# A change to a kernel

A Trainium2 kernel in Tile for eight cores. Each change is traced through the code before it is run; then its result is given, and at the end why.

## The inputs

From the reference program:

~~~python
D_MODEL = 1024
BATCH = 1
SEQ = 1024
DEPTH = 1
N_META = 16
BLK = 128
WINDOW = 128
ROPE_THETA = 10000.0
EPS = 1e-6
NEG_INF = -1e30
SWA_HQ = 8
SWA_HKV = 2
SWA_G = SWA_HQ // SWA_HKV
SWA_DH = 64
DIFF_H = 8
DIFF_DQ = 32
DIFF_DV = 2 * DIFF_DQ
IN_WIDTHS = (SWA_HQ * SWA_DH, SWA_HKV * SWA_DH, SWA_HKV * SWA_DH,
             DIFF_H * 2 * DIFF_DQ, DIFF_H * 2 * DIFF_DQ, DIFF_H * DIFF_DV)
IN_WIDTH = 2304
MIX_WIDTH = SWA_HQ * SWA_DH + DIFF_H * DIFF_DV
N_EXPERTS = 32
TOP_K = 4
D_FF = D_MODEL
SWIGLU_LIMIT = 7.0
SWIGLU_ALPHA = 1.702
MOE_BLK = 128
kernel_name = "hymba_swa_sink_diffattn_gptoss_moe"
_drawn_inputs = setup_float32
def setup_float32(seed: int = 0) -> dict:
    key = jax.random.key(0)
    ks = jax.random.split(key, 24)
    f32 = jnp.float32
    def nrm(k, shape, s):
        return jax.random.normal(k, shape, f32) * s
    def gain(k, shape):
        return 1.0 + 0.05 * jax.random.normal(k, shape, f32)
    return {
        "x": nrm(ks[0], (BATCH, SEQ, D_MODEL), 1.0),
        "meta_tokens": nrm(ks[1], (N_META, D_MODEL), 1.0),
        "g_attn": gain(ks[2], (DEPTH, D_MODEL)),
        "w_in": nrm(ks[3], (DEPTH, D_MODEL, IN_WIDTH), D_MODEL ** -0.5),
        "g_q_swa": gain(ks[4], (DEPTH, SWA_DH)),
        "g_k_swa": gain(ks[5], (DEPTH, SWA_DH)),
        "g_q_diff": gain(ks[6], (DEPTH, DIFF_DQ)),
        "g_k_diff": gain(ks[7], (DEPTH, DIFF_DQ)),
        "sink_swa": nrm(ks[8], (DEPTH, SWA_HQ), 0.5),
        "lambda_q1": nrm(ks[9], (DEPTH, DIFF_DQ), 0.1),
        "lambda_k1": nrm(ks[10], (DEPTH, DIFF_DQ), 0.1),
        "lambda_q2": nrm(ks[11], (DEPTH, DIFF_DQ), 0.1),
        "lambda_k2": nrm(ks[12], (DEPTH, DIFF_DQ), 0.1),
        "g_diff_head": gain(ks[13], (DEPTH, DIFF_DV)),
        "w_out": nrm(ks[14], (DEPTH, MIX_WIDTH, D_MODEL), MIX_WIDTH ** -0.5),
        "g_ffn": gain(ks[15], (DEPTH, D_MODEL)),
        "w_router": nrm(ks[16], (DEPTH, D_MODEL, N_EXPERTS), D_MODEL ** -0.5),
        "b_router": nrm(ks[17], (DEPTH, N_EXPERTS), 0.01),
        "w_mlp1": nrm(ks[18], (DEPTH, N_EXPERTS, D_MODEL, 2 * D_FF), D_MODEL ** -0.5),
        "b_mlp1": nrm(ks[19], (DEPTH, N_EXPERTS, 2 * D_FF), 0.02),
        "w_mlp2": nrm(ks[20], (DEPTH, N_EXPERTS, D_FF, D_MODEL), D_FF ** -0.5),
        "b_mlp2": nrm(ks[21], (DEPTH, N_EXPERTS, D_MODEL), 0.02),
    }
def setup_float32(seed=0):
    import zlib
    import numpy as np
    out = dict(_drawn_inputs(seed))
    spreads = {}
    factors = {'g_q_swa': 5.522,
     'g_k_swa': 3.717,
     'sink_swa': 8.0,
     'lambda_q2': 3.492,
     'b_mlp1': 5.73,
     'b_mlp2': 6.584}
    for name, (base, spread) in spreads.items():
        noise = np.random.default_rng([zlib.crc32(name.encode()), seed]).standard_normal(out[name].shape)
        drawn = base * np.exp(spread * noise) if base else spread * noise
        out[name] = __import__('jax').numpy.asarray(drawn.astype(out[name].dtype))
    for name, factor in factors.items():
        out[name] = (out[name] * factor).astype(out[name].dtype)
    return out
def setup_inputs():
    return {k: jnp.asarray(v).astype(jnp.bfloat16) for k, v in setup_float32(0).items()}
~~~

## The kernel

This version passes the check below. Parts that the changes do not touch are left out, as marked.

~~~python
import math
import numpy as np
import ml_dtypes
import concourse.bass as bass
from concourse import mybir
F32 = mybir.dt.float32
F16 = mybir.dt.float16
BF16 = mybir.dt.bfloat16
I32 = mybir.dt.int32
U32 = mybir.dt.uint32
OP = mybir.AluOpType
ACTF = mybir.ActivationFunctionType
AX = mybir.AxisListType.X
EPS = 1e-6
T = 1024
D = 1024
W = 256
# ... lines 18 to 35 left out
def kernel(tc, ins, outs):
    nc = tc.nc
    A = lambda k: ins[k][:]
    x = ins["x"][0]
    meta = ins["meta_tokens"][:, :]
    w_in = ins["w_in"][0]
    w_out = ins["w_out"][0]
    ident = np.eye(128, dtype=np.float32)
    ii, jj = np.meshgrid(np.arange(128), np.arange(128), indexing="ij")
    c_bf = np.concatenate(
        [ident, np.where(jj >= ii, 0.0, -1e30), np.where(jj <= ii, 0.0, -1e30)], axis=1
    ).astype(ml_dtypes.bfloat16)
    c_16 = np.concatenate(
        [ident, (ii < jj).astype(np.float32), np.broadcast_to(np.arange(128, dtype=np.float32), (128, 128)),
# ... lines 50 to 62 stand in the diff
    tokid = (np.arange(8)[None, None, :] * 128 + np.arange(128)[:, None, None] + np.zeros((1, 4, 1))).reshape(128, 32)
    c_32 = np.concatenate(
        [np.broadcast_to(reset.reshape(1, 32), (128, 32)), tokid,
         1024.0 + np.arange(128)[:, None], np.full((128, 64), -0.5), np.broadcast_to(np.arange(32.0), (128, 32)),
         1024.0 + np.arange(128)[:, None] + 128.0 * (np.arange(8)[None, :] % 2),
         np.broadcast_to(keyc, (128, 64)), np.eye(128, 32)],
        axis=1,
    ).astype(np.float32)
    d_rope = nc.inline_tensor(_rope_tables(), name="c_rope")
# ... lines 72 to 78 stand in the diff
    gated = nc.dram_tensor("gated", [1, 64], F16)
    pid = nc.sync.partition_id()
    per = tc.alloc_tile_pool(name="per", bufs=1)
    wps = [tc.alloc_tile_pool(name="wp0", bufs=1, side="right")]
    def ptile(shape, dt, name):
        return per.tile(shape, dt, name=name)
# ... lines 85 to 91 stand in the diff
    creset, ctok, cdump = c32[:, 0:32], c32[:, 32:64], c32[:, 64:65]
    cmh, ciota, cdump8 = c32[:, 65:129], c32[:, 129:161], c32[:, 161:169]
    ckey, cid32 = c32[:, 169:233], c32[:, 233:265]
# ... lines 95 to 101 stand in the diff
    gffn = ptile([128, D], BF16, "gffn")
    mixT = ptile([128, 8, 128], F16, "mixT")
    mixR = ptile([128, 8, 128], F16, "mixR")
    atp = tc.alloc_tile_pool(name="atp", bufs=1)
    ap1 = tc.alloc_tile_pool(name="ap1", bufs=1)
    ap2 = tc.alloc_tile_pool(name="ap2", bufs=2)
    psA = tc.alloc_tile_pool(name="psA", bufs=1, space=bass.MemoryType.PSUM)
    class Queue:
        last = None
        def dma_start(self, **kw):
            if self.last is None:
                r = nc.sync.dma_start(**kw)
            else:
                with tc.issue_after(self.last):
                    r = nc.sync.dma_start(**kw)
            self.last = r.ins
            return r
    sy = Queue()
    sy.dma_start(out=x_own[:], in_=x[bass.ds(pid * 128, 128), :])
    sy.dma_start(out=cbf[:], in_=d_bf[:, :])
    vrow = ap1.tile([8, 128], BF16, name="vrow")
    sy.dma_start(out=vrow[:], in_=A("g_attn").rearrange("o (t p) -> (o t) p", p=128))
    wcol = ap1.tile([128, 8, 2304], BF16, name="wcol")
    def load_cols(c0, n):
        sy.dma_start(out=wcol[:, :, c0:c0 + n], in_=w_in[:, c0:c0 + n].rearrange("(t p) f -> p t f", p=128))
    load_cols(0, 768)
    rope = ap1.tile([128, 2, 48], F32, name="rope")
    sy.dma_start(out=rope[:].rearrange("p a b -> p (a b)"), in_=d_rope[bass.ds(pid * 128, 128), :])
    ropem = ap1.tile([48, 2, 48], F32, name="ropem")
    sy.dma_start(out=ropem[:].rearrange("p a b -> p (a b)"), in_=d_rope[1024:1072, :])
    grow = ap1.tile([128, 192], BF16, name="grow")
    for dst, k, n in ((0, "g_q_diff", 32), (32, "g_q_swa", 64), (96, "g_k_diff", 32), (128, "g_k_swa", 64)):
        sy.dma_start(out=grow[:, dst:dst + n], in_=ins[k][0].partition_broadcast(128))
    xm = ap1.tile([48, D], BF16, name="xm")
    nc.gpsimd.memset(xm[:], 0.0)
    sy.dma_start(out=xm[0:16, :], in_=meta)
    sy.dma_start(out=xm[32:48, :], in_=meta)
    load_cols(768, 512)
    load_cols(1280, 512)
    sy.dma_start(out=c16[:], in_=d_16[:, :])
    load_cols(1792, 512)
    kv = pid // 4
    wm = ap1.tile([128, 8, 256], BF16, name="wm")
    for dst, off in ((0, pid * 64 + 1280), (64, kv * 64 + 512), (128, pid * 64 + 1792), (192, kv * 64 + 640)):
        sy.dma_start(out=wm[:, :, dst:dst + 64], in_=w_in[:, bass.ds(off, 64)].rearrange("(t p) f -> p t f", p=128))
    lamb = ap1.tile([128, 4, 32], BF16, name="lamb")
    for i, k in enumerate(("lambda_q1", "lambda_k1", "lambda_q2", "lambda_k2")):
        sy.dma_start(out=lamb[:, i, :], in_=ins[k][0].partition_broadcast(128))
    gdh = ap1.tile([128, 1], BF16, name="gdh")
    nc.gpsimd.memset(gdh[:], 1.0)
    sy.dma_start(out=gdh[64:128, :], in_=ins["g_diff_head"][0].unsqueeze(1))
    ghs = ap1.tile([128, 1], F32, name="ghs")
    nc.gpsimd.memset(ghs[:], 1.0)
    nc.gpsimd.memset(ghs[64:128, :], 1.0 - (0.8 - 0.6 * math.exp(-0.3 * 0)))
    sinkb = ap1.tile([128, 1], BF16, name="sinkb")
# ... lines 157 to 164 stand in the diff
    def load_w1(b, ev):
        w1 = wps[b].tile([128, 8, 2048], BF16, name="w1")
        for q in range(4):
            sy.dma_start(out=w1[:, 2 * q:2 * q + 2, :],
                         in_=ins["w_mlp1"][0, bass.ds(ev, 1), q * 256:(q + 1) * 256, :].rearrange("e (t p) f -> p (e t) f", p=128))
        return w1
    def load_w2(b, ev):
        w2 = wps[b].tile([128, 8, 1024], BF16, name="w2")
        for q in range(2):
            sy.dma_start(out=w2[:, 4 * q:4 * q + 4, :],
                         in_=ins["w_mlp2"][0, bass.ds(ev, 1), q * 512:(q + 1) * 512, :].rearrange("e (t p) f -> p (e t) f", p=128))
        return w2
    send = atp.tile([128, 8, 386], F16, name="send")
    recv = atp.tile([128, 8, 386], F16, name="recv")
    QT = atp.tile([128, 1024], F16, name="QT")
    KZ = atp.tile([128, 3, 1024], F16, name="KZ")
    KM = atp.tile([128, 48], F16, name="KM")
    KaM = atp.tile([128, 16], F16, name="KaM")
    vm = atp.tile([48, 129], F16, name="vm")
    zt = per.tile([128, D], F16, name="zt")
# ... lines 185 to 195 left out
    def x_terms(xt, n, col, tag):
# ... lines 197 to 207 left out
        sx2 = ap1.tile([128, 3], F32, name=f"sx{tag}")
        nc.vector.tensor_scalar(sx2[:n, 0:1], ssx[:n, col:col + 1], EPS / D, EPS * EPS, OP.mult, OP.add)
        nc.vector.tensor_scalar(sx2[:n, 1:2], ssx[:n, col:col + 1], 1.0 / D, EPS, OP.mult, OP.add)
        nc.scalar.activation(sx2[:n, 1:2], sx2[:n, 1:2], ACTF.Sqrt)
        nc.vector.reciprocal(sx2[:n, 2:3], sx2[:n, 1:2])
        return hi, lo, sx2
    xh, xl, sxx = x_terms(x_own, 128, 0, "o")
    def tables(rp, n, tag):
        tcs = ap1.tile([n, 2, 192], F32, name=f"tcs{tag}")
        for base in (0, 96):
            for off, fo, hf in ((0, 0, 16), (32, 16, 32)):
                b = base + off
                g = grow[:n, b:b + 2 * hf].rearrange("p (b d) -> p b d", d=hf)
                nc.gpsimd.tensor_tensor(tcs[:, 0, b:b + 2 * hf].rearrange("p (b d) -> p b d", d=hf), g,
# ... lines 222 to 228 stand in the diff
        eng = nc.gpsimd if n == 128 else nc.vector
        sq = ap2.tile([128, 512], F32, name="sq")[:].rearrange("p (h d) -> p h d", d=hd)
        nc.scalar.activation(sq[:n, :nh], src, ACTF.Square)
        ss = ap2.tile([128, 16], F32, name="ss")
# ... lines 233 to 246 stand in the diff
        pp = psA.tile([128, 512], F32, name="pp", tag="g", bufs=3)
        ops = [(t, dt) for t in terms for dt in range(8)]
        for i, (t, dt) in enumerate(ops):
            nc.tensor.matmul(pp[:, 0:n], t[:, dt, :], wcol[:, dt, c0:c0 + n], start=i == 0, stop=i == len(ops) - 1)
        return pp
    p_qa = proj(0, 512, (xh, xl))
    norm_rope(p_qa[:].rearrange("p (h d) -> p h d", d=64), 128, 8, 64, sxx, tcs_o, 32,
              lambda t1, t2: nc.vector.tensor_tensor(send[:, :, 64:128], t1[:, :8], t2[:, :8], OP.add))
    p_ka = proj(512, 256, (xh, xl))
    def put_ka(t1, t2):
        b4 = lambda t: _bc(t[:, 0:2, :].unsqueeze(2), [128, 2, 4, 64])
        nc.vector.tensor_tensor(send[:, :, 192:256].rearrange("p (k r) d -> p k r d", r=4), b4(t1), b4(t2), OP.add)
    norm_rope(p_ka[:, 0:128].rearrange("p (h d) -> p h d", d=64), 128, 2, 64, sxx, tcs_o, 128, put_ka)
    nc.scalar.activation(send[:, :, 321:385].rearrange("p (k r) d -> p k r d", r=4),
# ... lines 261 to 268 left out
    norm_rope(p_kd[:].rearrange("p (h d) -> p h d", d=32), 128, 16, 32, sxx, tcs_o, 96,
              lambda t1, t2: nc.vector.tensor_tensor(o2v(128), h2(t1), h2(t2), OP.add))
    p_vd = proj(1792, 512, (xh,))
    nc.scalar.activation(send[:, :, 256:320], p_vd[:].rearrange("p (h d) -> p h d", d=64), ACTF.Copy, scale=sxx[:, 2:3])
    with tc.collective(replica_groups=GROUP, shared_outs=[recv[:]], sems=1) as cc:
        cc.remote_dma_broadcast_einops(recv[:], send[:], remote_sem=cc.sems[0], rearrange="R p S f -> S p R f")
        cc.wait_inc(cc.sems[0], 16, acquire=[recv[:]])
    mh, ml, sxm = x_terms(xm, 48, 1, "m")
    pm = psA.tile([48, 256], F32, name="pm", tag="m")
    for i, (t, dt) in enumerate([(t, dt) for t in (mh, ml) for dt in range(8)]):
        nc.tensor.matmul(pm[:], t[:, dt, :], wm[:, dt, :], start=i == 0, stop=i == 15)
    kmt = ap1.tile([48, 128], F16, name="kmt")
    norm_rope(pm[:, 0:64].rearrange("p (h d) -> p h d", d=32), 48, 2, 32, sxm, tcs_m, 96,
              lambda t1, t2: nc.vector.tensor_tensor(kmt[:, 0:64].rearrange("p (h d) -> p h d", d=32),
                                                     t1[:48, 0:2], t2[:48, 0:2], OP.add))
    norm_rope(pm[:, 64:128].rearrange("p (h d) -> p h d", d=64), 48, 1, 64, sxm, tcs_m, 128,
# ... lines 285 to 296 stand in the diff
    nc.vector.tensor_tensor(lprod[:], lv[:, :, 0, :], lv[:, :, 1, :], OP.mult)
# ... lines 298 to 304 stand in the diff
    nc.vector.tensor_scalar(nlam[:], nlam[:], -lam_init, None, OP.add)
    nc.vector.tensor_scalar(gvec[:], gdh[:], ghs[:, 0:1], None, OP.mult)
    sinkf = atp.tile([128, 2], F32, name="sinkf")
    nc.vector.tensor_copy(sinkf[:, 0:1], sinkb[:])
# ... lines 309 to 314 stand in the diff
                     in_=w_out[half * 512:(half + 1) * 512, :].rearrange("(r d) f -> d r f", d=64))
    sy.dma_start(out=wr[:], in_=ins["w_router"][0].rearrange("(t p) e -> p t e", p=128))
# ... lines 317 to 326 stand in the diff
    nc.gpsimd.tensor_copy(ctok16[:], ctok)
    mixed = atp.tile([128, 8, 128], F16, name="mixed")
    negM = atp.tile([128, 8], F32, name="negM")
    rsum = ap1.tile([128, 8], F32, name="rsum")
    esink = ap1.tile([128, 8], F32, name="esink")
    for half in range(2):
        js = slice(half * 512, half * 512 + 512)
        tq = psA.tile([128, 4, 128], F16, name="tq", tag="o", bufs=2)
        tk = psA.tile([128, 4, 128], F16, name="tk", tag="st"[half])
        for r in range(4):
            nc.tensor.transpose(tk[:, r, :], recv[:, half * 4 + r, 128:256], id16)
        for r in range(4):
            nc.tensor.transpose(tq[:, r, :], recv[:, half * 4 + r, 0:128], id16)
        nc.vector.tensor_copy(KZ[0:32, 0, js], tk[0:32].rearrange("p r t -> p (r t)"))
        nc.scalar.copy(KZ[32:64, 1, js], tk[32:64].rearrange("p r t -> p (r t)"))
        nc.scalar.copy(QT[:, js], tq[:].rearrange("p r t -> p (r t)"))
        nc.vector.tensor_copy(KZ[64:128, 2, js], tk[64:128].rearrange("p r t -> p (r t)"))
    def swa(j):
# ... lines 345 to 360 left out
        nc.scalar.activation(P[:, 0:nk + 16], s_ps[:, 0:nk + 16], ACTF.Exp, bias=negM[:, j:j + 1], scale=0.125,
                             accum_out=rsum[:, j:j + 1])
# ... lines 363 to 371 left out
        for b in range(nb):
            nc.tensor.matmul(o_ps[:], PTs[:, b, :], recv[:, lo + b, 321:385], start=b == 0, stop=False)
        nc.tensor.matmul(o_ps[:], PTs[0:16, 3, :], vm[0:16, 65:129], start=False, stop=True)
        den = ap2.tile([128, 1], F32, name="den")
        nc.vector.tensor_tensor(den[:], esink[:, j:j + 1], rsum[:, j:j + 1], OP.add)
        nc.vector.reciprocal(den[:], den[:])
        nc.vector.tensor_scalar(mixed[:, j, 0:64], o_ps[:], den[:], None, OP.mult)
    for c in range(2):
        qs = slice(c * 512, (c + 1) * 512)
        PT = ap2.tile([128, 8, 2, 512], F16, name="PT")
        ov = [psA.tile([128, 4, 65], F32, name="o2", tag="o", bufs=2) for part in range(2)]
        def pv(kt):
            for part in range(2):
                for qt in range(4):
                    nc.tensor.matmul(ov[part][:, qt, :], PT[:, kt, part, qt * 128:(qt + 1) * 128], recv[:, kt, 256:321],
                                     start=False, stop=kt == 7, skip_group_check=True)
# ... lines 388 to 399 stand in the diff
                        nc.tensor.matmul(ov[part][:, qt, :], PTm[part * 32:part * 32 + 16, qt * 128:(qt + 1) * 128],
                                         vm[part * 32:part * 32 + 16, 0:65], start=qt == 0, stop=False,
                                         skip_group_check=True)
            else:
                pv(kt - 1)
# ... lines 405 to 410 stand in the diff
        nc.vector.tensor_scalar(rc[:, 1, :], rc[:, 1, :], nlam[:], None, OP.mult)
        od = ap2.tile([128, 2, 4, 64], F32, name="od")
        for part in range(2):
            nc.vector.tensor_tensor(od[:, part], ov[part][:, :, 0:64], _bc(rc[:, part, :].unsqueeze(2), [128, 4, 64]), OP.mult)
        nc.vector.tensor_tensor(od[:, 0], od[:, 0], od[:, 1], OP.add)
        nc.vector.tensor_tensor(od[:, 1], od[:, 0], od[:, 0], OP.mult)
        vs = ap2.tile([128, 4], F32, name="vs")
        nc.vector.tensor_reduce(vs[:], od[:, 1], axis=AX, op=OP.add)
# ... lines 419 to 424 stand in the diff
            nc.tensor.transpose(mt[:, qt, :], mixed[:, c * 4 + qt, :], id16)
        nc.vector.tensor_scalar(mixT[:, c * 4:c * 4 + 4, :], mt[:], gvec[:], None, OP.mult)
    with tc.collective(replica_groups=GROUP, shared_outs=[mixR[:]], sems=1) as cc:
        cc.remote_dma_broadcast_einops(mixR[:], mixT[:], remote_sem=cc.sems[0], rearrange="R p S f -> S p R f")
        cc.wait_inc(cc.sems[0], 16, acquire=[mixR[:]])
    psA.release()
# ... lines 431 to 446 stand in the diff
    for hf in range(2):
        nc.tensor.matmul(mps[hf][:], idb, x_own[:, hf * 512:(hf + 1) * 512], start=True, stop=False)
    for hf in range(2):
        for r in range(8):
            nc.tensor.matmul(mps[hf][:], mixR[:, r, :], wo[:, r, hf * 512:(hf + 1) * 512], start=False, stop=r == 7)
        nc.scalar.activation(junk2[:], mps[hf][:], ACTF.Square, accum_out=ssh[:, hf:hf + 1])
    nc.vector.tensor_tensor(ssh[:, 2:3], ssh[:, 0:1], ssh[:, 1:2], OP.add)
    nc.vector.tensor_scalar(ssh[:, 2:3], ssh[:, 2:3], 1.0 / D, EPS, OP.mult, OP.add)
    nc.gpsimd.tensor_tensor(ssh[:, 3:4], ssh[:, 2:3], cmh[:, 0:1], OP.pow)
    vtp = psM.tile([128, 8, 128], F16, name="vtp", tag="xp")
    vT = bp1.tile([128, 8, 128], F16, name="vT")
    for hf in range(2):
        cs = slice(hf * 512, (hf + 1) * 512)
        nc.vector.scalar_tensor_tensor(v16[:, cs], mps[hf][:], ssh[:, 3:4], gffn[:, cs], OP.mult, OP.mult)
        for dt in range(hf * 4, hf * 4 + 4):
            nc.tensor.transpose(vtp[:, dt, :], v16[:, dt * 128:(dt + 1) * 128], id16)
        nc.scalar.copy(vT[:, hf * 4:hf * 4 + 4, :], vtp[:, hf * 4:hf * 4 + 4, :])
    lgp = yps[0][:, 0:32]
# ... lines 465 to 472 stand in the diff
        lg = bp1.tile([128, 32], F32, name="lg")
        nc.vector.tensor_copy(lg[:], lgp)
        top = bp1.tile([128, 8], F32, name="top")
        tix = bp1.tile([128, 8], U32, name="tix")
# ... lines 477 to 480 left out
        nc.scalar.activation(ex[:], lg[:], ACTF.Exp, bias=ntop[:])
# ... lines 482 to 484 left out
        nc.vector.tensor_tensor(sel[:], _bc(ciota.unsqueeze(1), [128, 4, 32]), _bc(tixf[:].unsqueeze(2), [128, 4, 32]), OP.is_equal)
        selm = bp1.tile([128, 32], F32, name="selm")
        nc.vector.tensor_reduce(selm[:], sel[:].rearrange("p k e -> p e k"), axis=AX, op=OP.add)
        gs = bp1.tile([128, 1], F32, name="gs")
        nc.vector.scalar_tensor_tensor(ex[:], ex[:], 1.0, selm[:], OP.mult, OP.mult, accum_out=gs[:])
        nc.vector.reciprocal(gs[:], gs[:])
        gate_t = bp1.tile([128, 32], F32, name="gate_t")
        nc.vector.tensor_scalar(gate_t[:], ex[:], gs[:], None, OP.mult)
# ... lines 493 to 498 stand in the diff
    gidx = bp1.tile([128, 4, 8], U32, name="gidx")
# ... lines 500 to 505 stand in the diff
        nc.vector.tensor_reduce(Gsel[:, k, :], gm[:], axis=AX, op=OP.add)
    def slots(k0, K):
        n = K * 8
        col = 64 + k0 * 16
        gflat = Gsel[:, k0:k0 + K, :].rearrange("p e r -> p (e r)")
        m16 = bp1.tile([128, n], F16, name=f"m16_{k0}")
        nc.vector.tensor_scalar(m16[:], gflat, 0.0, None, OP.is_gt)
        cp1, cp0 = yps[0][:, col:col + n], yps[0][:, col + n:col + 2 * n]
        nc.tensor.matmul(cp1, ones16, m16[:], start=True, stop=True)
        nc.tensor.matmul(cp0, tri16, m16[:], start=True, stop=True)
        big = bp1.tile([128, n], F32, name=f"big{k0}")
        nc.vector.tensor_scalar(big[:], m16[:], -4096.0, 4096.0, OP.mult, OP.add)
        G16 = bp1.tile([128, n], F16, name=f"G16_{k0}")
# ... lines 519 to 537 left out
        for i in range(K):
            k = k0 + i
            Am = bp1.tile([128, 8, 128], F16, name="Am", tag="Am", bufs=2)
            nc.vector.tensor_tensor(Am[:], _bc(iota16.unsqueeze(1), [128, 8, 128]),
                                    _bc(dmf[:, 1, i * 8:i * 8 + 8].unsqueeze(2), [128, 8, 128]), OP.is_equal)
            tabp = psM.tile([128, 24], F32, name="tabp", tag="bp", bufs=2)
# ... lines 544 to 548 left out
            nc.vector.tensor_scalar(sx[:, k], tab[:, k, 2, :], -1.0, 1.0, OP.mult, OP.add)
            nc.vector.tensor_tensor(sx[:, k], sx[:, k], _bc(cdump, [128, 8]) if k < 3 else cdump8, OP.mult)
            nc.vector.tensor_tensor(sidx[:, k], sx[:, k], tab[:, k, 0, :], OP.add)
        ntot = incl[:].rearrange("p (e r) -> p e r", r=8)[:, :, 7]
        nc.vector.tensor_copy(ovf[:, k0:k0 + K], ntot)
        for p in range(4):
# ... lines 555 to 562 stand in the diff
    nc.tensor.matmul(call, ones16, mall[:], start=True, stop=True)
    cnt = bp1.tile([128, 32], F32, name="cnt")
    nc.vector.tensor_reduce(cnt[:], call.rearrange("p (r e) -> p e r", e=32), axis=AX, op=OP.add)
    key = bp1.tile([128, 32], F32, name="key")
    nc.vector.tensor_tensor(key[:], cnt[:], ckey[:, 0:32], OP.mult)
    nc.vector.tensor_tensor(key[:], key[:], ckey[:, 32:64], OP.add)
    colv = bp1.tile([32, 4], F32, name="colv")
    j32 = bp1.tile([32, 32], F32, name="j32")
    nc.vector.scalar_tensor_tensor(j32[:], key[0:32], 1.0, cid32[0:32], OP.mult, OP.mult, accum_out=colv[:, 0:1])
    nc.vector.scalar_tensor_tensor(j32[:], cnt[0:32], 1.0, cid32[0:32], OP.mult, OP.mult, accum_out=colv[:, 1:2])
    nc.vector.scalar_tensor_tensor(j32[:], key[0:32], colv[:, 0:1], ones16[0:32, 0:32], OP.is_gt, OP.mult, accum_out=colv[:, 2:3])
    perm = bp1.tile([32, 32], F16, name="perm")
    nc.vector.tensor_scalar(perm[:], ciota[0:32], colv[:, 2:3], None, OP.is_equal)
    ccol = bp1.tile([32, 128], F16, name="ccol")
    nc.vector.tensor_scalar(ccol[:], ones16[0:32, :], colv[:, 1:2], None, OP.mult)
    nc.tensor.matmul(yps[1][:, 256:288], ccol[:], perm[:], start=True, stop=True)
    nc.tensor.matmul(yps[1][:, 288:320], pidx16[0:32, :], perm[:], start=True, stop=True)
# ... lines 580 to 586 stand in the diff
    myr = bp1.tile([128, 1], F32, name="myr")
    oh8 = bp1.tile([128, 8], F32, name="oh8")
# ... lines 589 to 631 stand in the diff
                nc.tensor.transpose(xp[:, dt, :], xg[:, dt * 128:(dt + 1) * 128], id16)
# ... lines 633 to 639 stand in the diff
        nc.vector.tensor_copy(vec[:], vp[:])
        nc.vector.tensor_scalar(vec[:, 8:16], vec[:, 8:16], 1.0, None, OP.add)
        nv = nc.tensor.value_load(cnti[0:1, k:k + 1, p:p + 1].rearrange("p a b -> p (a b)"), min_val=1, max_val=W)
        rg = nc.tensor.shape_register(k)
        nc.tensor.move_shape([rg], [[(1, nv)]])
        H = bp2.tile([128, 8, W], BF16, name="H")
        gl = bp2.tile([128, 8, W], F16, name="gl", bufs=1)
        sg = bp2.tile([128, 8, W], F16, name="sg", bufs=1)
        ln = bp2.tile([128, 8, W], F16, name="ln", bufs=1)
        for ft in range(8):
            mp = mps[turn[0] % 3]
# ... lines 651 to 683 left out
        if not last:
            for dt in range(8):
                mlp2(dt)
            for s in range(2):
                back(s, 0, 8, acc[:, :], False)
        else:
            for h in range(2):
                for c in range(2):
                    cs = slice(c * 256, (c + 1) * 256)
                    for m in (4, 2, 1):
                        nc.vector.tensor_tensor(rcv[h][:, 0:m, cs], rcv[h][:, 0:m, cs], rcv[h][:, m:2 * m, cs], OP.add)
                    hs = h_sb[:, h * 512 + c * 256:h * 512 + (c + 1) * 256]
                    nc.vector.tensor_tensor(hs, hs, rcv[h][:, 0, cs], OP.add)
            for h in range(2):
                for dt in range(h * 4, h * 4 + 4):
# ... lines 699 to 710 stand in the diff
                                                   rearrange="R (S p) f -> S p R f")
# ... lines 712 to 717 stand in the diff
            cc.remote_dma_broadcast_einops(rcv[h][:], acc2[h][0:T, :], remote_sem=cc.sems[h], rearrange="R (S p) f -> S p R f")
        for h in range(2):
            cc.wait_inc(cc.sems[h], 16, acquire=[rcv[h][:]])
    bp2.release()
    fp = tc.alloc_tile_pool(name="fp", bufs=1)
    every = [fp.tile([128, 8, 512], BF16, name=f"every{h}") for h in range(2)]
    for h in range(2):
        for r in range(8):
            nc.tensor.matmul(mps[h][:], id16, rcv[h][:, r, :], start=r == 0, stop=r == 7)
        nc.vector.tensor_tensor(fin[h][:], mps[h][:], h_sb[:, h * 512:(h + 1) * 512], OP.add)
# ... lines 728 to 733 left out
        sy.dma_start(out=outs[0][0].rearrange("(r p) f -> p r f", p=128)[:, :, h * 512:(h + 1) * 512], in_=every[h][:])
# ... lines 735 to 740 left out
~~~

## The check

Each version is built for the chip and then run in the instruction-level simulator with its race detector on. The run must end, and the outputs must be finite and agree with the reference within bounds. A version can fail by a data race, a semaphore race, a deadlock, NaN or inf, wrong values, a read of memory that it has not written, or a refusal by the build. The simulator fills memory that was never written with NaN and refuses most reads of bytes that still belong to an earlier tile. Tile gives a tile its slot at its first write; tiles of one tag take their slots in the order in which the code first writes them, while other ready work may be reordered; a deadlock over slots is found when the kernel is built.

## Change 1, to the kernel above

~~~diff
--- before.py
+++ after.py
@@ -50,13 +50,13 @@
          np.ones((128, 128), np.float32), ii.astype(np.float32)],
         axis=1,
     ).astype(np.float16)
-    own = np.zeros((8, 128, 42), np.float32)
+    own = np.zeros((8, 128, 72), np.float32)
     for c in range(8):
         own[c, :, c] = 1.0
         own[c, :, 8 + 4 * c] = 1.0
-        own[c, :, 40] = 4 * c
+        own[c, :, 40 + 4 * c + 1] = 1.0
     ei = np.arange(32)
-    is_dyn = ei % 4 != 0
+    is_dyn = ei % 4 >= 2
     keyc = np.concatenate([np.where(is_dyn, 32.0, 0.0), np.where(is_dyn, 31.0 - ei, -1.0 - ei)])
     reset = np.ones((4, 8), np.float32)
     reset[:, 0] = 0.0
@@ -72,7 +72,7 @@
     d_bf = nc.inline_tensor(c_bf, name="c_bf")
     d_16 = nc.inline_tensor(c_16, name="c_16")
     d_32 = nc.inline_tensor(c_32, name="c_32")
-    d_own = nc.inline_tensor(own.reshape(1024, 42), name="c_own")
+    d_own = nc.inline_tensor(own.reshape(1024, 72), name="c_own")
     vall = nc.dram_tensor("vall", [T, D], F16)
     acc = nc.dram_tensor("acc", [T + 128, D], F16)
     acc2 = [nc.dram_tensor(f"acc2_{h}", [T + 256, 512], F16) for h in range(2)]
@@ -85,7 +85,7 @@
     cbf = ptile([128, 384], BF16, "cbf")
     c16 = ptile([128, 640], F16, "c16")
     c32 = ptile([128, 32 + 32 + 1 + 64 + 32 + 8 + 64 + 32], F32, "c32")
-    cown = ptile([128, 42], F32, "cown")
+    cown = ptile([128, 72], F32, "cown")
     idb, mprev, mnext = cbf[:, 0:128], cbf[:, 128:256], cbf[:, 256:384]
     id16, tri16, iota16, ones16 = c16[:, 0:128], c16[:, 128:256], c16[:, 256:384], c16[:, 384:512]
     pidx16 = c16[:, 512:640]
@@ -95,7 +95,6 @@
     ctok16 = ptile([128, 32], F16, "ctok16")
     vecT = ptile([128, 8], F32, "vecT")
     x_own = ptile([128, D], BF16, "x_own")
-    wo = ptile([128, 8, D], BF16, "wo")
     h_sb = ptile([128, D], F32, "h_sb")
     wr = ptile([128, 8, 32], BF16, "wr")
     br = ptile([1, 32], BF16, "br")
@@ -157,8 +156,8 @@
     sy.dma_start(out=sinkb[:], in_=ins["sink_swa"][0].partition_broadcast(128))
     sy.dma_start(out=c32[:], in_=d_32[:, :])
     sy.dma_start(out=cown[:], in_=d_own[bass.ds(pid * 128, 128), :])
-    def load_bias(ev):
-        brow = wps[0].tile([24, 128], BF16, name="brow", bufs=2)
+    def load_bias(ev, tag="brow"):
+        brow = wps[0].tile([24, 128], BF16, name=tag, bufs=2 if tag == "brow" else 1)
         sy.dma_start(out=brow[0:16, :], in_=ins["b_mlp1"][0, bass.ds(ev, 1), :].rearrange("e (t p) -> (e t) p", p=128))
         sy.dma_start(out=brow[16:24, :], in_=ins["b_mlp2"][0, bass.ds(ev, 1), :].rearrange("e (t p) -> (e t) p", p=128))
         return brow
@@ -222,7 +221,9 @@
                                         _bc(rp[:, 0, fo:fo + hf].unsqueeze(1), [n, 2, hf]), OP.mult)
                 nc.gpsimd.tensor_tensor(tcs[:, 1, b + hf:b + 2 * hf], g[:, 0, :], rp[:, 1, fo:fo + hf], OP.mult)
                 nc.vector.scalar_tensor_tensor(tcs[:, 1, b:b + hf], g[:, 1, :], -1.0, rp[:, 1, fo:fo + hf], OP.mult, OP.mult)
-        return tcs
+        t16 = ap1.tile([n, 2, 192], F16, name=f"t16{tag}")
+        nc.gpsimd.tensor_copy(t16[:], tcs[:])
+        return tcs, t16
     tcs_o = tables(rope, 128, "o")
     tcs_m = tables(ropem, 48, "m")
     def norm_rope(src, n, nh, hd, sxr, tcs, tb, outs_):
@@ -233,14 +234,17 @@
         nc.vector.tensor_reduce(ss[:n, :nh], sq[:n, :nh], axis=AX, op=OP.add)
         nc.scalar.activation(ss[:n, :nh], ss[:n, :nh], ACTF.Sqrt, bias=sxr[:n, 0:1], scale=1.0 / hd)
         nc.vector.reciprocal(ss[:n, :nh], ss[:n, :nh])
-        qn = ap2.tile([128, 512], F32, name="qn")[:].rearrange("p (h d) -> p h d", d=hd)
+        et = F16 if hd == 32 else F32
+        tcs = tcs[1 if hd == 32 else 0]
+        eng = nc.vector if hd == 32 else eng
+        qn = ap2.tile([128, 512], et, name=f"qn{hd}")[:].rearrange("p (h d) -> p h d", d=hd)
         nc.vector.tensor_tensor(qn[:n, :nh], src, _bc(ss[:n, :nh].unsqueeze(2), [n, nh, hd]), OP.mult)
         hf = hd // 2
-        t2 = ap2.tile([128, 512], F32, name="t2")[:].rearrange("p (h d) -> p h d", d=hd)
+        t2 = ap2.tile([128, 512], et, name=f"t2{hd}")[:].rearrange("p (h d) -> p h d", d=hd)
         for o in range(2):
             eng.tensor_tensor(t2[:n, :nh, o * hf:(o + 1) * hf], qn[:n, :nh, (1 - o) * hf:(2 - o) * hf],
                                     _bc(tcs[:, 1, tb + o * hf:tb + (o + 1) * hf].unsqueeze(1), [n, nh, hf]), OP.mult)
-        t1 = ap2.tile([128, 512], F32, name="t1")[:].rearrange("p (h d) -> p h d", d=hd)
+        t1 = ap2.tile([128, 512], et, name=f"t1{hd}")[:].rearrange("p (h d) -> p h d", d=hd)
         nc.vector.tensor_tensor(t1[:n, :nh], qn[:n, :nh], _bc(tcs[:, 0, tb:tb + hd].unsqueeze(1), [n, nh, hd]), OP.mult)
         outs_(t1, t2)
     def proj(c0, n, terms):
@@ -285,12 +289,15 @@
               lambda t1, t2: nc.vector.tensor_tensor(kmt[:, 64:128].rearrange("p (h d) -> p h d", d=64),
                                                      t1[:48, 0:1], t2[:48, 0:1], OP.add))
     nc.scalar.activation(vm[:, 0:64], pm[:, 128:192], ACTF.Copy, scale=sxm[:48, 2:3])
-    nc.scalar.activation(vm[:, 65:129], pm[:, 192:256], ACTF.Copy, scale=sxm[:48, 2:3])
+    meta_last = nc.scalar.activation(vm[:, 65:129], pm[:, 192:256], ACTF.Copy, scale=sxm[:48, 2:3])
     kmp = psA.tile([128, 48], F16, name="kmp", tag="m")
     nc.tensor.transpose(kmp[:], kmt[:], id16[0:48, 0:48])
     nc.vector.tensor_copy(KM[0:32, 0:16], kmp[0:32, 0:16])
     nc.vector.tensor_copy(KM[32:64, 32:48], kmp[32:64, 32:48])
     nc.vector.tensor_copy(KaM[64:128, :], kmp[64:128, 0:16])
+    warm = psA.tile([128, 512], F32, name="warm", tag="g", bufs=3)
+    for _ in range(11):
+        nc.tensor.matmul(warm[:], id16, send[:, 0:4, 128:256], start=True, stop=True)
     gvec = atp.tile([128, 1], F32, name="gvec")
     lprod = ap1.tile([128, 2, 32], F32, name="lprod")
     lv = lamb[:].rearrange("p (a b) d -> p a b d", b=2)
@@ -298,7 +305,8 @@
     lsum = ap1.tile([128, 2], F32, name="lsum")
     nc.vector.tensor_reduce(lsum[:], lprod[:], axis=AX, op=OP.add)
     lexp = ap1.tile([128, 2], F32, name="lexp")
-    nc.scalar.activation(lexp[:], lsum[:], ACTF.Exp)
+    with tc.issue_after(meta_last.ins):
+        nc.scalar.activation(lexp[:], lsum[:], ACTF.Exp)
     nlam = atp.tile([128, 1], F32, name="nlam")
     lam_init = 0.8 - 0.6 * math.exp(-0.3 * 0)
     nc.vector.tensor_tensor(nlam[:], lexp[:, 1:2], lexp[:, 0:1], OP.subtract)
@@ -309,6 +317,20 @@
     nc.vector.tensor_scalar(sinkf[:, 1:2], sinkb[:], -1.0, None, OP.mult)
     def gate(src, col):
         sy.dma_start(out=gated[0:1, col:col + 8], in_=src)
+    gb = ap1.tile([128, 4], F32, name="gb")
+    for i, c0 in ((0, 0), (1, 96)):
+        nc.vector.tensor_reduce(gb[:, i:i + 1], grow[:, c0:c0 + 32], axis=AX, op=OP.max, apply_absolute_value=True)
+    nc.vector.tensor_tensor(gb[:, 2:3], gb[:, 0:1], gb[:, 1:2], OP.mult)
+    dscale = atp.tile([128, 1], F32, name="dscale")
+    unsafe = atp.tile([128, 1], I32, name="unsafe")
+    nc.vector.tensor_scalar(dscale[:], gb[:, 2:3], 10.0 * 32 ** -0.5, 32 ** -0.5, OP.is_le, OP.mult)
+    nc.vector.tensor_scalar(unsafe[:], gb[:, 2:3], 10.0 * 32 ** -0.5, None, OP.is_gt)
+    ap2.release()
+    ap1.release()
+    psA.release()
+    wps.append(tc.alloc_tile_pool(name="wp1", bufs=1, side="right"))
+    wop = tc.alloc_tile_pool(name="wop", bufs=1, side="right")
+    wo = wop.tile([128, 8, D], BF16, name="wo")
     gate(recv[0:1, 0, 0:8], 0)
     for half in range(2):
         sy.dma_start(out=wo[half * 64:(half + 1) * 64],
@@ -317,10 +339,8 @@
     sy.dma_start(out=br[:], in_=A("b_router"))
     sy.dma_start(out=gffn[:], in_=ins["g_ffn"][0].partition_broadcast(128))
     weights = [(load_bias(pid * 4), load_w1(0, pid * 4), load_w2(0, pid * 4))]
-    ap2.release()
-    ap1.release()
-    psA.release()
-    wps.append(tc.alloc_tile_pool(name="wp1", bufs=1, side="right"))
+    for j in range(9):
+        sy.dma_start(out=acc[j * 128:(j + 1) * 128, :], in_=zt[:])
     ap1 = tc.alloc_tile_pool(name="ap1b", bufs=1)
     ap2 = tc.alloc_tile_pool(name="ap2b", bufs=2)
     psA = tc.alloc_tile_pool(name="psA2", bufs=1, space=bass.MemoryType.PSUM)
@@ -388,12 +408,12 @@
         stm = psA.tile([128, 2, 512], F32, name="stm", tag="big", bufs=2)
         nc.tensor.matmul(stm[0:48, 0, :], KM[:], QT[:, qs], start=True, stop=True)
         PTm = ap2.tile([48, 512], F16, name="PTm")
-        nc.scalar.activation(PTm[:], stm[0:48, 0, :], ACTF.Exp, scale=32 ** -0.5)
+        nc.scalar.activation(PTm[:], stm[0:48, 0, :], ACTF.Exp, scale=dscale[0:48, :])
         for kt in range(8):
             st = psA.tile([128, 2, 512], F32, name="st", tag="big", bufs=2)
             for part in range(2):
                 nc.tensor.matmul(st[:, part, :], KZ[:, part, kt * 128:(kt + 1) * 128], QT[:, qs], start=True, stop=True)
-            nc.scalar.activation(PT[:, kt], st[:], ACTF.Exp, scale=32 ** -0.5)
+            nc.scalar.activation(PT[:, kt], st[:], ACTF.Exp, scale=dscale[:])
             if kt == 0:
                 for part in range(2):
                     for qt in range(4):
@@ -405,6 +425,10 @@
             if kt % 2 == 0:
                 swa(c * 4 + kt // 2)
         pv(7)
+        if c == 1:
+            wst = psA.tile([128, 2, 512], F32, name="wst", tag="big", bufs=2)
+            for _ in range(9):
+                nc.tensor.matmul(wst[:, 0, :], id16, PT[:, 7, 1, :], start=True, stop=True)
         rc = ap2.tile([128, 2, 4], F32, name="rc")
         for part in range(2):
             nc.vector.reciprocal(rc[:, part, :], ov[part][:, :, 64])
@@ -419,6 +443,52 @@
         nc.vector.tensor_scalar(vs[:], vs[:], 1 / 64, 1e-5, OP.mult, OP.add)
         nc.gpsimd.tensor_tensor(vs[:], vs[:], cmh[:, 0:4], OP.pow)
         nc.vector.tensor_tensor(mixed[:, c * 4:c * 4 + 4, 64:128], od[:, 0], _bc(vs[:].unsqueeze(2), [128, 4, 64]), OP.mult)
+    redo = nc.values_load(unsafe[0:1, 0:1], min_val=0, max_val=1)
+    with tc.If(redo > 0):
+        for j in range(8):
+            ob = ap2.tile([128, 2, 64], F32, name="ob")
+            for part in range(2):
+                fs = psA.tile([128, 2, 512], F32, name="fs", tag="big", bufs=2)
+                fm = psA.tile([128, 16], F32, name="fm", tag="s")
+                q = QT[:, j * 128:(j + 1) * 128]
+                for hf in range(2):
+                    nc.tensor.matmul(fs[:, hf, :], q, KZ[:, part, hf * 512:(hf + 1) * 512], start=True, stop=True)
+                nc.tensor.matmul(fm[:], q, KM[:, part * 32:part * 32 + 16], start=True, stop=True)
+                mx3 = ap2.tile([128, 4], F32, name="mx3")
+                nc.vector.tensor_reduce(mx3[:, 0:1], fs[:].rearrange("p a b -> p (a b)"), axis=AX, op=OP.max)
+                nc.vector.tensor_reduce(mx3[:, 1:2], fm[:], axis=AX, op=OP.max)
+                nc.vector.tensor_tensor(mx3[:, 2:3], mx3[:, 0:1], mx3[:, 1:2], OP.max)
+                nc.vector.tensor_scalar(mx3[:, 3:4], mx3[:, 2:3], -(32 ** -0.5), None, OP.mult)
+                fP = ap2.tile([128, 1040], F16, name="fP")
+                nc.scalar.activation(fP[:, 0:1024], fs[:].rearrange("p a b -> p (a b)"), ACTF.Exp, bias=mx3[:, 3:4],
+                                     scale=32 ** -0.5, accum_out=mx3[:, 0:1])
+                nc.scalar.activation(fP[:, 1024:1040], fm[:], ACTF.Exp, bias=mx3[:, 3:4], scale=32 ** -0.5,
+                                     accum_out=mx3[:, 1:2])
+                nc.vector.tensor_tensor(mx3[:, 2:3], mx3[:, 0:1], mx3[:, 1:2], OP.add)
+                nc.vector.reciprocal(mx3[:, 2:3], mx3[:, 2:3])
+                fT = psA.tile([128, 8, 128], F16, name="fT", tag="t")
+                fTm = psA.tile([16, 128], F16, name="fTm", tag="s")
+                for kt in range(8):
+                    nc.tensor.transpose(fT[:, kt, :], fP[:, kt * 128:(kt + 1) * 128], id16)
+                nc.tensor.transpose(fTm[:], fP[:, 1024:1040], id16)
+                fS = ap2.tile([128, 8, 128], F16, name="fS")
+                fSm = ap2.tile([16, 128], F16, name="fSm")
+                nc.vector.tensor_copy(fS[:], fT[:])
+                nc.vector.tensor_copy(fSm[:], fTm[:])
+                fo = psA.tile([128, 64], F32, name="fo", tag="o", bufs=2)
+                for kt in range(8):
+                    nc.tensor.matmul(fo[:], fS[:, kt, :], recv[:, kt, 256:320], start=kt == 0, stop=False)
+                nc.tensor.matmul(fo[:], fSm[:], vm[0:16, 0:64], start=False, stop=True)
+                if part == 1:
+                    nc.vector.tensor_tensor(mx3[:, 2:3], mx3[:, 2:3], nlam[:], OP.mult)
+                nc.vector.tensor_scalar(ob[:, part, :], fo[:], mx3[:, 2:3], None, OP.mult)
+            nc.vector.tensor_tensor(ob[:, 0, :], ob[:, 0, :], ob[:, 1, :], OP.add)
+            vr = ap2.tile([128, 1], F32, name="vr")
+            nc.vector.scalar_tensor_tensor(ob[:, 1, :], ob[:, 0, :], 1.0, ob[:, 0, :], OP.mult, OP.mult, accum_out=vr[:])
+            nc.vector.tensor_scalar(vr[:], vr[:], 1 / 64, 1e-5, OP.mult, OP.add)
+            nc.gpsimd.tensor_tensor(vr[:], vr[:], cmh[:, 0:1], OP.pow)
+            nc.vector.tensor_scalar(mixed[:, j, 64:128], ob[:, 0, :], vr[:], None, OP.mult)
+    sy.last = None
     for c in range(2):
         mt = psA.tile([128, 4, 128], F16, name="mt", tag="st"[c])
         for qt in range(4):
@@ -431,16 +501,12 @@
     ap2.release()
     ap1.release()
     atp.release()
-    gate(mixR[0:1, 0, 0:8], 8)
-    for j in range(9):
-        sy.dma_start(out=acc[j * 128:(j + 1) * 128, :], in_=zt[:])
     bp1 = tc.alloc_tile_pool(name="bp1", bufs=1)
     psM = tc.alloc_tile_pool(name="psM", bufs=1, space=bass.MemoryType.PSUM)
     mps = [psM.tile([128, 512], F32, name=f"mp{i}") for i in range(3)]
     yps = [psM.tile([128, 512], F32, name=f"yp{i}") for i in range(2)]
-    for i in range(9):
-        nc.tensor.matmul((mps[2], yps[0], yps[1])[i % 3][:], id16, mixT[:, 0:4, :].rearrange("p a b -> p (a b)"),
-                         start=True, stop=True)
+    for i in range(3):
+        nc.tensor.matmul((mps[2], yps[0], yps[1])[i][:], id16, c16[:, 0:512], start=True, stop=True)
     junk2 = bp1.tile([128, 512], F16, name="junk2")
     ssh = bp1.tile([128, 4], F32, name="ssh")
     v16 = bp1.tile([128, D], F16, name="v16")
@@ -465,8 +531,6 @@
     for dt in range(8):
         nc.tensor.matmul(lgp, vT[:, dt, :], wr[:, dt, :], start=dt == 0, stop=False)
     nc.tensor.matmul(lgp, ones16[0:1, :], br[:], start=False, stop=True)
-    for hf in range(2):
-        nc.scalar.copy(h_sb[:, hf * 512:(hf + 1) * 512], mps[hf][:])
     Gall = bp1.tile([128, 8, 32], F32, name="Gall")
     with tc.collective(replica_groups=GROUP, shared_outs=[vall[:, :], Gall[:]], sems=2) as cc:
         cc.remote_dma_broadcast_einops(vall[:, :], v16[:], remote_sem=cc.sems[0], repeat="R p f -> S (R p) f")
@@ -493,6 +557,8 @@
         cc.remote_dma_broadcast_einops(Gall[:], gate_t[:], remote_sem=cc.sems[1], repeat="R p e -> S p R e")
         cc.wait_inc(cc.sems[1], 16, acquire=[Gall[:]])
         cc.wait_inc(cc.sems[0], 16, acquire=[vall[:, :]])
+    for hf in range(2):
+        nc.scalar.copy(h_sb[:, hf * 512:(hf + 1) * 512], mps[hf][:])
     Gsel = bp1.tile([128, 4, 8], F32, name="Gsel")
     cnti = bp1.tile([128, 4, 4], I32, name="cnti")
     tab = bp1.tile([128, 4, 3, 8], F32, name="tab")
@@ -500,6 +566,7 @@
     sx = bp1.tile([128, 4, 8], F32, name="sx")
     sidx = bp1.tile([128, 4, 8], U32, name="sidx")
     ovf = bp1.tile([128, 4], F32, name="ovf")
+    ovp = bp1.tile([128, 4, 4], I32, name="ovp")
     def select(k, onehot):
         gm = bp1.tile([128, 8, 32], F32, name="gm")
         nc.vector.tensor_tensor(gm[:], Gall[:], _bc(onehot.unsqueeze(1), [128, 8, 32]), OP.mult)
@@ -555,8 +622,10 @@
             cl = bp1.tile([128, K], F32, name=f"cl{k0}_{p}")
             nc.vector.tensor_scalar(cl[:], ntot, float(-W * p), 1.0, OP.add, OP.max)
             nc.vector.tensor_scalar(cnti[:, k0:k0 + K, p], cl[:], float(W), None, OP.min)
+            nc.vector.tensor_scalar(ovp[:, k0:k0 + K, p], ntot, float(W * p), None, OP.is_gt)
     select(0, cown[:, 8:40])
-    slots(0, 1)
+    select(1, cown[:, 40:72])
+    slots(0, 2)
     mall = bp1.tile([128, 256], F16, name="mall")
     nc.vector.tensor_scalar(mall[:], Gall[:].rearrange("p r e -> p (r e)"), 0.0, None, OP.is_gt)
     call = yps[1][:, 0:256]
@@ -580,7 +649,8 @@
     srt = bp1.tile([128, 2, 32], F32, name="srt")
     nc.vector.tensor_copy(srt[:], yps[1][:, 256:320].rearrange("p (a b) -> p a b", a=2))
     load = bp1.tile([128, 8], F32, name="load")
-    nc.vector.tensor_copy(load[:], cnt[:].rearrange("p (c f) -> p c f", f=4)[:, :, 0])
+    cnt4 = cnt[:].rearrange("p (c f) -> p c f", f=4)
+    nc.vector.tensor_tensor(load[:], cnt4[:, :, 0], cnt4[:, :, 1], OP.add)
     ck = bp1.tile([128, 8], F32, name="ck")
     cm = bp1.tile([128, 8, 8], F32, name="cm")
     cr = bp1.tile([128, 8], F32, name="cr")
@@ -589,43 +659,35 @@
     eidf = bp1.tile([128, 4], F32, name="eidf")
     eidi = bp1.tile([128, 4], I32, name="eidi")
     io8 = ciota[:, 0:8]
-    for r in range(3):
+    for r in range(2):
         rs = slice(8 * r, 8 * r + 8)
         nc.vector.scalar_tensor_tensor(ck[:], load[:], 8.0, io8, OP.mult, OP.add)
         nc.vector.tensor_tensor(cm[:], _bc(ck[:].unsqueeze(2), [128, 8, 8]), _bc(ck[:].unsqueeze(1), [128, 8, 8]), OP.is_gt)
         nc.vector.tensor_reduce(cr[:], cm[:], axis=AX, op=OP.add)
         nc.vector.scalar_tensor_tensor(oh8[:], cr[:], 1.0, cown[:, 0:8], OP.mult, OP.mult, accum_out=myr[:])
         nc.vector.tensor_scalar(oh8[:], io8, myr[:], None, OP.is_equal)
-        nc.vector.scalar_tensor_tensor(oh8[:], oh8[:], 1.0, srt[:, 1, rs], OP.mult, OP.mult, accum_out=eidf[:, r + 1:r + 2])
-        nc.vector.tensor_copy(eidi[:, r + 1:r + 2], eidf[:, r + 1:r + 2])
-        if r < 2:
+        nc.vector.scalar_tensor_tensor(oh8[:], oh8[:], 1.0, srt[:, 1, rs], OP.mult, OP.mult, accum_out=eidf[:, r + 2:r + 3])
+        nc.vector.tensor_copy(eidi[:, r + 2:r + 3], eidf[:, r + 2:r + 3])
+        if r < 1:
             nc.vector.tensor_tensor(cm[:], _bc(cr[:].unsqueeze(2), [128, 8, 8]), _bc(io8.unsqueeze(1), [128, 8, 8]), OP.is_equal)
             nc.vector.tensor_tensor(cm[:], cm[:], _bc(srt[:, 0, rs].unsqueeze(1), [128, 8, 8]), OP.mult)
             nc.vector.tensor_reduce(cr[:], cm[:], axis=AX, op=OP.add)
             nc.vector.tensor_tensor(load[:], load[:], cr[:], OP.add)
-    oh = bp1.tile([128, 32], F32, name="oh")
-    for k in range(1, 4):
-        nc.vector.tensor_scalar(oh[:], ciota, eidf[:, k:k + 1], None, OP.is_equal)
-        select(k, oh[:])
-    slots(1, 3)
-    ovi = bp1.tile([128, 1], I32, name="ovi")
-    ovm = bp1.tile([128, 1], F32, name="ovm")
-    nc.vector.tensor_reduce(ovm[:], ovf[:], axis=AX, op=OP.max)
-    nc.vector.tensor_scalar(ovi[:], ovm[:], float(W), None, OP.is_gt)
     rcv = [bp1.tile([128, 8, 512], F16, name=f"rcv{h}") for h in range(2)]
+    wop.release()
     bp2 = tc.alloc_tile_pool(name="bp2", bufs=2)
     nc.scalar.activation(ssh[:, 0:1], gate_t[:, 0:1], ACTF.Sigmoid)
-    for j in range(16):
-        sy.dma_start(out=acc2[j // 8][(j % 8) * 128:(j % 8 + 1) * 128, :], in_=zt[:, 0:512])
     turn = [0, 0]
-    evs = [pid * 4]
-    for k in range(1, 4):
+    evs = [pid * 4, pid * 4 + 1]
+    gate(Gall[0:1, 0, 0:4].bitcast(F16), 8)
+    weights.append((load_bias(evs[1]), load_w1(1, evs[1]), load_w2(1, evs[1])))
+    for k in range(2, 4):
         ev = nc.sync.value_load(eidi[0:1, k:k + 1], min_val=0, max_val=31)
         evs.append(ev)
-    def gather(k, s0):
-        XT = bp2.tile([128, 8, W], BF16, name="XT")
+    def gather(k, s0, tag=""):
+        XT = bp2.tile([128, 8, W], BF16, name="XT" + tag, bufs=1 if tag else 2)
         for s in range(2):
-            xg = bp2.tile([128, D], F16, name="xg")
+            xg = bp2.tile([128, D], F16, name="xg" + tag, bufs=1 if tag else 2)
             nc.gpsimd.indirect_dma_start(xg[:], None, vall[:, :], bass.IndirectOffsetOnAxis(gidx[:, k, s0 + s:s0 + s + 1], 0))
             xp = psM.tile([128, 8, 128], F16, name="xp", tag="xp", bufs=1)
             for dt in range(8):
@@ -633,7 +695,7 @@
             nc.vector.tensor_copy(XT[:, :, s * 128:(s + 1) * 128], xp[:])
         return XT
     def expert(k, p, brow, w1, w2, XT):
-        last = k == 3
+        last = k == 3 and p == 0
         vp = psM.tile([128, 24], BF16, name="vp", tag="bp", bufs=2)
         nc.tensor.transpose(vp[:], brow[:], idb[0:24, 0:24])
         vec = bp2.tile([128, 24], F32, name="vec")
@@ -699,12 +761,25 @@
                     mlp2(dt)
                 sc = [back(s, h * 4, h * 4 + 4, acc2[h][:, :], True) for s in range(2)]
                 tc.declare_no_dep(sc[1].ins, sc[0].ins, reason="the two tiles hold different tokens and dump rows")
-    XTs = [gather(0, 0)]
+    def overflow():
+        over = nc.values_load(ovi[0:1, 0:1], min_val=0, max_val=1)
+        with tc.If(over > 0):
+            for k in range(4):
+                for p in range(1, 4 if k < 3 else 2):
+                    more = nc.values_load(ovp[0:1, k:k + 1, p:p + 1].rearrange("p a b -> p (a b)"), min_val=0, max_val=1)
+                    with tc.If(more > 0):
+                        sy.last = None
+                        expert(k, p, load_bias(evs[k], "brow_o"), load_w1(0, evs[k]), load_w2(0, evs[k]), gather(k, 2 * p, "_o"))
+        sy.last = None
+    XTs = [gather(0, 0), gather(1, 0)]
     for k in range(4):
-        if k > 0:
+        if k >= 2:
             weights.append((load_bias(evs[k]), load_w1(k % 2, evs[k]), load_w2(k % 2, evs[k])))
             XTs.append(gather(k, 0))
         if k == 3:
+            for j in range(16):
+                sy.dma_start(out=acc2[j // 8][(j % 8) * 128:(j % 8 + 1) * 128, :], in_=zt[:, 0:512])
+            overflow()
             with tc.collective(replica_groups=GROUP, shared_outs=[rcv[0][:], rcv[1][:]], sems=2) as cc:
                 for h in range(2):
                     cc.remote_dma_broadcast_einops(rcv[h][:], acc[0:T, h * 512:(h + 1) * 512], remote_sem=cc.sems[h],
@@ -712,6 +787,16 @@
                 for h in range(2):
                     cc.wait_inc(cc.sems[h], 16, acquire=[rcv[h][:]])
         expert(k, 0, *weights[k], XTs[k])
+        if k == 0:
+            oh = bp1.tile([128, 32], F32, name="oh")
+            for k in range(2, 4):
+                nc.vector.tensor_scalar(oh[:], ciota, eidf[:, k:k + 1], None, OP.is_equal)
+                select(k, oh[:])
+            slots(2, 2)
+            ovi = bp1.tile([128, 1], I32, name="ovi")
+            ovm = bp1.tile([128, 1], F32, name="ovm")
+            nc.vector.tensor_reduce(ovm[:], ovf[:], axis=AX, op=OP.max)
+            nc.vector.tensor_scalar(ovi[:], ovm[:], float(W), None, OP.is_gt)
     fin = [bp1.tile([128, 512], BF16, name=f"fin{h}") for h in range(2)]
     with tc.collective(replica_groups=GROUP, shared_outs=[rcv[0][:], rcv[1][:]], sems=2) as cc:
         for h in range(2):
~~~

### Trace

1. Hunks in order.
 - `own` 42→72 columns: one-hots for experts 4c and 4c+1; `is_dyn` becomes `ei % 4 >= 2`.
 - `wo` leaves `per`; `load_bias` gains a tag.
 - `tables` also returns an F16 copy; `norm_rope` uses F16 tiles for hd 32.
 - `warm` (tag "g") and an ordering edge on `lexp`.
 - `gb`, `dscale`, `unsafe`; earlier pool releases; new pool `wop`; earlier zeroing of `acc`; runtime exp scale; `wst` (tag "big").
 - `tc.If(redo > 0)`: second attention path on tags big, s, t, o.
 - Fewer warm-up matmuls; `h_sb` copy moved.
 - Routing split into two fixed and two dynamic experts; `ovp`; `overflow()`; second `slots` call after expert 0.

2. Own table. Core 7 gets columns 7, 36 and 40+28+1=69, all under 72. `cown` is [128, 72], and `cown[:, 8:40]` and `cown[:, 40:72]` are 32 wide like `ciota`. The old column 40 (value 4c) has no printed reader.

3. F16 rope. Is every byte of `tcs` written before `t16` copies it? For base 0 and 96, offsets 0 (hf 16) and 32 (hf 32) cover columns b..b+32 and b+32..b+96, in plane 0 by one op and in plane 1 by two halves: 192 columns per plane. The 48-row meta table has matching `n`. Both `tcs_o` and `tcs_m` are tuples and `norm_rope` unpacks them. Tag names are qn32/64, t232/264, t132/164, with no clash. Normalised values stay below about sqrt(32) times the gain, safe in F16, and no reduction ends in F16: `ss` stays F32.

4. Warm matmuls. `send[:, 0:4, 128:256]` is 4×128=512 F16 columns, one F32 bank. Columns 128:192 come from the `o2v(128)` write and 192:256 from `put_ka`, both traced earlier. The results are never read. `wst` reads `PT[:, 7, 1, :]`, written by the kt=7 Exp. The later three use `c16[:, 0:512]`, loaded from `d_16`.

5. Exp scale. `gb` reads `grow` columns 0:32 and 96:128, where the loads place g_q_diff and g_k_diff, with `ap1` still open. Gains are 1+0.05·normal and neither name is in `factors`; the product is near 1.3, below 10/sqrt(32)=1.77. So `dscale` = 1·0.1768 and `unsafe` = 0. The `[128,1]` F32 scale is a legal ACTIVATE operand per the Trainium skill's ScalarE page, and `dscale[0:48, :]` matches `stm[0:48]`.

6. Early release. Do any readers of `ap1` remain after it? `gb`, `lamb`, `sinkb` and `gdh` are consumed above; `recv`, `wo`, weights and `zt` appear below, and no tile of the old `ap1`. The `wo` DMA may wait for old `ap1` bytes, but every load into `ap1` stands ahead in the sync queue, so the wait ends. `wop` sits above `wp1` on the right and is released first, after its matmul readers were traced; `w1` in `wp1` is requested afterwards.

7. Space in the attention phase, in bytes.
 - `per` printed: 768+1280+1060+288+64+32+2048+4096+512+64+2048+2048+2048+2048 = 18404.
 - `atp`: 6176·2+2048+6144+96+32+258+2048 and about 60 = 23038.
 - `ap2b`: PT 32768, PTm 2048, od 4096, P about 1600, PTs about 2048, then ob 1024, fP 4160, fS 4096, fSm 512, small about 300: 52652.
 - Right side: wp0 32768+16384+512+256 = 49920, wp1 49152, wop 16384: 115456.
 - With 64 for `ap1b`: 209614 of about 212992. This fits by some 3 KB; the `swa` tile declarations are left out, so the P and PTs sizes are inferred from use and the margin is not proven.

8. PSUM in the If. Tags o (2), s, t and big (2×2 banks) make 8. `fm` and `fTm` share the one "s" slot: `fm`'s last reader is the second Exp, and `fTm` takes transposes of that Exp's output, so the release precedes the first write. At the next part `fm` waits for `tensor_copy(fSm[:], fTm[:])`, which precedes it. `fT` alternates likewise. No cycle arises. `fo` uses tag o after both `ov` tiles were read. The body does not run here, since `redo` is 0.

9. Queue edges over the Ifs. Could `issue_after` name an instruction outside its block? After the redo block stands `sy.last = None`; each inner overflow block starts with the same line and the function ends with it.

10. MoE selection. Ranks 0–15 are the 16 dynamic keys, because static keys are negative. Rounds r=0,1 use `srt[:, 1, 0:8]` and `8:16`, and write `eidf` columns 2 and 3; columns 0 and 1 are never read. `load` sums both fixed experts. Each core receives a distinct rank, so all 32 experts are covered once.

11. `slots(0, 2)`: n=16, yps[0] columns 64:80 and 80:96. `slots(2, 2)`: 96:112 and 112:128, after expert 0. Does its `start=True` clear an open expert group in that bank? Expert lines are partly left out; Tile orders same-bank accesses within `yps[0]` whatever their columns, but the output slices are not printed. This stays a risk without a shown fault. The inner `for k in range(2, 4)` rebinds k, yet the outer loop assigns it anew and nothing that follows in that iteration reads it.

12. Slots of weights. brow has 2: experts 0 and 1, then expert 2 after 0 and expert 3 after 1. w1 and w2 in wp0 serve 0, 2 and overflow; in wp1 1 and 3. When `overflow` is traced, expert 2 is already traced, so wp0 is releasable; `brow_o`, `XT_o` and `xg_o` avoid the held expert-3 tiles. XT (2): 0, 1, then 2 after 0, 3 after 1. `ovi`, `ovp` and `gidx` for k=2,3 are written before `gather(2, 0)` and `overflow`. `wo`'s 16384 bytes leave the MoE phase while about 6.4 KB enter.

13. Overflow bounds. For k=3, dump rows use `cdump8`, up to 1024+127+128=1279, while `acc` has 1152 rows. With p=1 and `acc`, odd tiles could go out of bounds. It needs the expert of a second-round rank to exceed 256 tokens; the mean is 1024·4/32=128 and these are the lighter eight of sixteen, so `more` is expected to be 0.

14. Moved waits. The removed `gate(mixR...)` only paced DMAs; the new one reads `Gall` as 4 F32 = 8 F16 into columns 8:16. `h_sb` is copied from `mps[0]` and `mps[1]` before any expert write in the trace. `acc2` zeroing now precedes expert 3's scatters and is the only earlier writer. `acc` zeroing precedes every scatter.

15. Forecast: no printed line leads to a failure on this data. The riskiest new access is the k=3 overflow scatter into `acc`, closed for these inputs by the `more > 0` guard; next come the thin space margin and the late `slots(2, 2)` in yps[0]. A pass is expected.

Verdict before the run: it passes the check (chance of passing: 75 in 100).

### Result

The version passed the check.

## Why change 1 passed

A near version deadlocked:

~~~text
concourse.bass_interp.DeadlockException: Deadlock detected!
Tile brow_3166 (needed by I-3150, BassTileConditionalBlock from kernel.py::764) is waiting for a slot of tag 'brow' (without tag= or offset=, a tile's tag is its name) of pool 'wp0' (bufs=2); only 1 of that tag's slots is held (by brow_3080), but this control-flow block can't start until as many are free as its body uses.
If the tiles on a line above must be live at the same time, raise bufs= for their tag or give some of them another tag.
Core 0, ins I-6483, InstRemoteDMABroadcastHostgenTriggerAnt from kernel.py::783 deadlocked waiting for instruction I-6466, InstDMACopy from kernel.py::742 to complete in instruction I-6483
[cut]
~~~

From that version to this one (the hunks that bear on the fault; 4 others are left out):

~~~diff
--- before.py
+++ after.py
@@ -158,6 +157,6 @@
     sy.dma_start(out=c32[:], in_=d_32[:, :])
     sy.dma_start(out=cown[:], in_=d_own[bass.ds(pid * 128, 128), :])
-    def load_bias(ev):
-        brow = wps[0].tile([24, 128], BF16, name="brow", bufs=2)
+    def load_bias(ev, tag="brow"):
+        brow = wps[0].tile([24, 128], BF16, name=tag, bufs=2 if tag == "brow" else 1)
         sy.dma_start(out=brow[0:16, :], in_=ins["b_mlp1"][0, bass.ds(ev, 1), :].rearrange("e (t p) -> (e t) p", p=128))
         sy.dma_start(out=brow[16:24, :], in_=ins["b_mlp2"][0, bass.ds(ev, 1), :].rearrange("e (t p) -> (e t) p", p=128))
@@ -683,8 +685,8 @@
         ev = nc.sync.value_load(eidi[0:1, k:k + 1], min_val=0, max_val=31)
         evs.append(ev)
-    def gather(k, s0):
-        XT = bp2.tile([128, 8, W], BF16, name="XT")
+    def gather(k, s0, tag=""):
+        XT = bp2.tile([128, 8, W], BF16, name="XT" + tag, bufs=1 if tag else 2)
         for s in range(2):
-            xg = bp2.tile([128, D], F16, name="xg")
+            xg = bp2.tile([128, D], F16, name="xg" + tag, bufs=1 if tag else 2)
             nc.gpsimd.indirect_dma_start(xg[:], None, vall[:, :], bass.IndirectOffsetOnAxis(gidx[:, k, s0 + s:s0 + s + 1], 0))
             xp = psM.tile([128, 8, 128], F16, name="xp", tag="xp", bufs=1)
@@ -768,5 +770,5 @@
                     with tc.If(more > 0):
                         sy.last = None
-                        expert(k, p, load_bias(evs[k]), load_w1(0, evs[k]), load_w2(0, evs[k]), gather(k, 2 * p))
+                        expert(k, p, load_bias(evs[k], "brow_o"), load_w1(0, evs[k]), load_w2(0, evs[k]), gather(k, 2 * p, "_o"))
         sy.last = None
     XTs = [gather(0, 0), gather(1, 0)]
~~~

The easiest place to break is the overflow block, traced before `expert(3, 0, ...)`. When `overflow()` is traced, expert 2's `weights.append` has run, and so has expert 3's `load_bias(evs[k])`, on tag "brow" with `bufs=2`. Expert 3's row is written but not read until after the block. The message states the rule: a control-flow block "can't start until as many are free as its body uses".

In the near version the body called `load_bias(evs[k])`, so it needed a slot of tag 'brow'. The message says one slot is held, by brow_3080, likely expert 3's row, and the block is still refused, so its body is counted as needing both. The holder's reader comes after the block, and the block waits for that slot; the collective's trigger then waits on the `InstDMACopy`.

Here the body calls `load_bias(evs[k], "brow_o")`, a tag with `bufs=1` that nothing outside the block uses. `gather(k, 2 * p, "_o")` does the same for XT, whose plain tag has two slots, one of them held by expert 3, and gives xg a tag of its own too. `load_w1(0, ...)` and `load_w2(0, ...)` need only the wp0 slot that expert 2 has finished with. Moving `wo` into `wop`, released before `bp2`, likely makes room for the added tiles (not run).

On a chip. No chip run of this version is shown, and a pass in the simulator leaves that open.

The trace in hindsight. The forecast was right. Step 12 decided it: it names `brow_o`, `XT_o` and `xg_o` as avoiding the held expert-3 tiles, though not the rule that a block needs all its body's slots free at once. For xg it is wrong: expert 3's xg tiles are last read by the transposes in `gather`, traced before the block, so none of them has to stay held across it.

Step 7's sums hold: the `per` terms listed add to 18404 and the total to 209614. It rested on left-out P and PTs shapes.

Step 13's "1024+127+128=1279" against 1152 rows is right, and the loop `range(1, 4 if k < 3 else 2)` does let k=3 in; that path was not shown to run, so the doubt stays open. Step 11 rested on left-out output slices. The pass settles space, and the late `slots(2, 2)` in the simulator only.

To carry over. When a conditional block is traced while a later-read tile already holds a slot, check for each tag of which the body first writes a tile that all the slots the body counts can be free before the block starts, or that the body has tags of its own.
